# A change to a kernel

A Trainium2 kernel in raw Bass for eight cores. Each change is traced through the code before it is run; then its result is given, and at the end why.

## The inputs

From the reference program:

~~~python
D_MODEL = 1024
BATCH = 8
SEQ = 2048
DEPTH = 1
DEC_BATCH = 128
DEC_SEQ = 8
PAST_LEN = 16384
POOL_WINDOWS = (2, 4, 8, 16)
N_POOL_GROUPS = len(POOL_WINDOWS)
POOL_GROUP = D_MODEL // 8
D_POOL = N_POOL_GROUPS * POOL_GROUP
POOL_BUF = max(POOL_WINDOWS) - 1
HEAD_DIM = 128
D_HGRN = D_MODEL
N_HEADS = D_HGRN // HEAD_DIM
CHUNK = 64
D_FF = ((8 * D_MODEL // 3 + 255) // 256) * 256
D_IN = D_POOL + 4 * D_HGRN + 2 * D_MODEL
ALPHA = (2.0 * DEPTH) ** 0.25
BETA = (8.0 * DEPTH) ** -0.25
LN_EPS = 1e-5
RMS_EPS = 1e-6
def setup_inputs(seed: int = 0) -> dict:
    key = jax.random.key(seed)
    ks = jax.random.split(key, 24)
    nrm = lambda k, shape, s: jax.random.normal(k, shape, jnp.float32) * s
    Dl = DEPTH
    return {
        "x_prompt": nrm(ks[0], (BATCH, SEQ, D_MODEL), 1.0),
        "x_sample": nrm(ks[1], (DEC_BATCH, DEC_SEQ, D_MODEL), 1.0),
        "state_pool": nrm(ks[2], (Dl, DEC_BATCH, POOL_BUF, D_POOL), 1.0),
        "state_hgrn": nrm(ks[3], (Dl, DEC_BATCH, N_HEADS, HEAD_DIM, HEAD_DIM), 0.5),
        "c_prompt": nrm(ks[4], (BATCH, D_MODEL), 1.0),
        "c_sample": nrm(ks[5], (DEC_BATCH, D_MODEL), 1.0),
        "w_ada": nrm(ks[6], (Dl, D_MODEL, 6 * D_MODEL), 0.5 * D_MODEL ** -0.5),
        "b_ada": nrm(ks[7], (Dl, 6 * D_MODEL), 0.01),
        "w_in": nrm(ks[8], (Dl, D_MODEL, D_IN), D_MODEL ** -0.5),
        "w_pool_grp": nrm(ks[9], (Dl, N_POOL_GROUPS, POOL_GROUP, POOL_GROUP), POOL_GROUP ** -0.5),
        "pool_scale": 1.0 + nrm(ks[10], (Dl, D_POOL), 0.1),
        "lb_logits": nrm(ks[11], (Dl + 1, D_HGRN), 0.1),
        "hgrn_norm_w": 1.0 + nrm(ks[12], (Dl, D_HGRN), 0.1),
        "w_a": nrm(ks[13], (Dl, D_POOL, D_MODEL), BETA * D_POOL ** -0.5),
        "w_b": nrm(ks[14], (Dl, D_HGRN, D_MODEL), BETA * D_HGRN ** -0.5),
        "w_out": nrm(ks[15], (Dl, D_MODEL, D_MODEL), BETA * D_MODEL ** -0.5),
        "ln1_g": 1.0 + nrm(ks[16], (Dl, D_MODEL), 0.1),
        "ln1_b": nrm(ks[17], (Dl, D_MODEL), 0.01),
        "w_gate": nrm(ks[18], (Dl, D_MODEL, D_FF), D_MODEL ** -0.5),
        "w_up": nrm(ks[19], (Dl, D_MODEL, D_FF), D_MODEL ** -0.5),
        "w_down": nrm(ks[20], (Dl, D_FF, D_MODEL), BETA * D_FF ** -0.5),
        "ln2_g": 1.0 + nrm(ks[21], (Dl, D_MODEL), 0.1),
        "ln2_b": nrm(ks[22], (Dl, D_MODEL), 0.01),
    }
~~~

## The kernel

This version passes the check below. Parts that the changes do not touch are left out, as marked.

~~~python
import numpy as np
from contextlib import ExitStack
import concourse.bass as bass
import concourse.mybir as mybir
from concourse.bass_utils import run_bass_kernel_spmd
F32 = mybir.dt.float32
BF16 = mybir.dt.bfloat16
I32 = mybir.dt.int32
AF = mybir.ActivationFunctionType
ALU = mybir.AluOpType
ALPHA = 2.0 ** 0.25
LN_EPS = 1e-5
# ... lines 13 to 15 left out
NT = 2176
NWB = 6
NSTG = 3
NCONS = 1104
TILES = [(0, 512), (512, 512), (1024, 512), (1536, 512), (2048, 128)]
def build_nc():
    nc = bass.Bass("TRN2", target_bir_lowering=False)
    din = lambda n, s: nc.dram_tensor(n, list(s), F32, kind="ExternalInput").ap()
    dout = lambda n, s: nc.dram_tensor(n, list(s), F32, kind="ExternalOutput").ap()
# ... lines 25 to 37 left out
    d_spT = din("spT", [128, 4, 16, 15])
    d_shg = din("shg", [16, 8, 128, 128])
    o_yT = dout("yT", [128, 8, NT])
    o_zpp = dout("zpp", [128, 4, 15])
# ... lines 42 to 46 left out
    with es:
        ARENA_F = 53200
        arena = es.enter_context(nc.sbuf_tensor("arena", [128, ARENA_F], F32))
        apos = [0]
        def carve_at(off, nel, dt):
            nb = nel * (2 if dt == BF16 else 4)
            assert off % 4 == 0 and off + nb <= ARENA_F * 4, "arena overflow"
            a = arena[:, off // 4:(off + nb + 3) // 4]
            return a.bitcast(BF16)[:, :nel] if dt == BF16 else a
        def carve(nel, dt):
            off = apos[0]
            apos[0] += (nel * (2 if dt == BF16 else 4) + 63) // 64 * 64
            return carve_at(off, nel, dt)
        v3 = lambda a, n0: a.rearrange("p (a b) -> p a b", a=n0)
        s3 = lambda a: a.rearrange("p (a b) -> p a b", a=16)
        CONS = carve(NCONS, F32)
        SMALL = carve(64, F32)
# ... lines 64 to 71 left out
        WPG = v3(carve(512, BF16), 4)
        Z32 = carve(128, F32)
# ... lines 74 to 76 left out
        WBF = [carve(2048, BF16) for _ in range(NWB)]
# ... lines 78 to 81 left out
        UT = v3(carve(8 * NT, BF16), 8)
        HT = UT
        yhg_off = apos[0]
        YHG = v3(carve(8 * NT, BF16), 8)
# ... lines 86 to 106 left out
        SBF = [v3(carve(8 * 128, BF16), 8) for _ in range(3)]
        NHP = [carve(128, F32) for _ in range(2)]
        RS = [carve(17, F32) for _ in range(2)]
# ... lines 110 to 112 left out
        RSB = [v3(carve(36, BF16), 2) for _ in range(2)]
        h_end = apos[0]
        XIN = [v3(carve_at(yhg_off + i * 16384, 4096, F32), 8) for i in range(2)]
        WPGS = carve_at(yhg_off, 512, F32)
        apos[0] = g_off
# ... lines 118 to 136 stand in the diff
        TS1 = carve_at(x2_off + 12288 + 8192, 1024, F32)
        late_off = yhg_off + 64 * 1024
        AT, S_off = [], late_off + 12 * 1024
        for u in range(22):
            row = []
            for ti in range(4):
                if u >= 6:
                    off = yhg_off + (16 * ti + u - 6) * 1024
                elif u >= 4:
                    off = late_off + (4 + 2 * ti + u - 4) * 1024
                elif ti == 3:
# ... lines 148 to 157 left out
        WD = [carve_at(x2_off + 12288 + i * 2816, 1408, BF16) for i in range(4)]
# ... lines 159 to 168 left out
        INVC = v3(CONS[:, 400:464], 4)
        E64, E8 = CONS[:, 464:976], CONS[:, 976:1104]
        PSC = SMALL[:, 0:4]
# ... lines 172 to 174 left out
        PS = [es.enter_context(nc.psum_tensor("PS%d" % i, [128, 512], F32)) for i in range(8)]
# ... lines 176 to 179 left out
        units, UI = [], {}
# ... lines 181 to 212 left out
        wslot = lambda w: WBF[w % NWB] if w < wd0 else WD[w - wd0]
        HJ = [(h, t) for h in range(8) for t in range(5)]
        NJ = len(HJ)
# ... lines 216 to 232 left out
        def ring(kind, i, sem, v):
            RI[(kind, i)] = len(RO)
            RO.append((kind, i))
            RC.append((sem, v))
# ... lines 237 to 241 left out
        for it in range(NJ + LAGY + 1):
# ... lines 243 to 251 left out
            if it < NJ and it % 5 == 4:
# ... lines 253 to 255 left out
        freed = {}
        for i in range(24):
            freed[UI[("ada", i)]] = ("mod", i + 1)
        for h in range(8):
            freed[UI[("q", h)]] = ("pg", 5 * h + 5)
# ... lines 261 to 269 stand in the diff
        FO += [(u, ti) for u in (2, 3) for ti in range(3)] + [(u, 3) for u in range(4)] + [(u, 4) for u in range(4)]
        FSTEP = {}
        for f, o in enumerate((19, 22, 27, 30, 40, 40, 41, 42, 43, 44, 45, 46, 47, 48, 49, 50)):
            FSTEP.setdefault(o, []).append(f)
# ... lines 274 to 277 left out
        FPREV, before = [], {}
        for f in range(110):
            FPREV.append(before.get(FSET[f]))
            before[FSET[f]] = f
            freed[UI[("gu", FO[f][0])]] = ("ff", 2 * f + 2)
        names = ["cst", "sml", "ctl", "bad", "wpl", "setup", "sct", "wpgc", "co", "mod", "modt", "modx", "cast", "xi0", "xi1", "u", "us",
                 "pf", "pq", "pg", "pv", "ktt", "att", "kv", "po", "rs", "rb",
                 "th", "fa", "qs", "kc", "sg", "os", "vt", "sb", "s0b", "np",
                 "pp", "rr", "rp", "kt", "qd", "qx", "am", "st", "sa", "t1", "nv", "y", "rsc",
                 "q2", "vx", "s0p", "s0l", "s0s", "nps",
                 "z", "zc", "za", "mt", "yp", "ypa", "zs", "zsl", "zpo", "zso", "dv",
                 "mg", "ta", "tm", "mrg", "out", "xo", "rbq", "lns", "lnv", "lnc", "lnb", "lnm", "lnx", "ht", "xa", "xsp",
                 "xr0", "xr1", "xr2", "ff", "fs", "at", "dn", "xd", "xl0", "xl1", "xl2", "xl3", "xl4", "yl", "yst"]
        names += ["stg%d" % i for i in range(NSTG)]
        s = {n: es.enter_context(nc.semaphore(n)) for n in names}
        LAGS = {0: (3, 6, 4, 7), 1: (1, 3, 2, 4)}
        def ln_steps(which, kind):
            lp, lb, ls, lq = LAGS[which]
            at = {}
            for ti in range(5):
                if kind == "pair":
                    for k in range(8):
                        at.setdefault(8 * ti + k + lp, []).append(("pair", ti, k))
                    at.setdefault(8 * ti + 7 + lb, []).append(("bcast", ti, 0))
# ... lines 302 to 313 left out
        def _(e):
            def unit_ready(w):
                e.wait_ge(s["cast"], w + 1)
# ... lines 317 to 322 left out
            def mm8(out, wv, col, act, c0, n, sem, kc=8):
                for k in range(kc):
                    i = e.matmul(out, lhsT=wv[:, k, col:col + 128], rhs=act[:, k, c0:c0 + n], start=k == 0, stop=k == kc - 1)
                i.then_inc(sem, 1)
            def mods(i):
# ... lines 328 to 330 left out
                bk = rbank("mod", i)
# ... lines 332 to 335 left out
            def scores(i):
# ... lines 337 to 339 left out
                if i:
                    e.wait_ge(s["kc"], i)
# ... lines 342 to 354 left out
            def states(i):
                h, t = HJ[i]
                e.wait_ge(s["kc"], i + 1)
                e.wait_ge(s["vt"], i + 1)
                if i:
                    e.wait_ge(s["st"], ST0[i])
                    if h:
                        e.wait_ge(s["sa"], 4 * h)
# ... lines 363 to 366 left out
                else:
                    e.wait_ge(s["vx"], h + 1)
                    for g in range(4):
                        if g >= 2:
                            e.wait_ge(s["sa"], 4 * h + g - 1)
                        e.matmul(PS[5 + g % 2][:, :], lhsT=KTT[g * 32:(g + 1) * 32, 0, :], rhs=VX[g * 32:(g + 1) * 32, :, :],
                                 start=True, stop=True).then_inc(s["kv"], 1)
            def outs(i):
# ... lines 375 to 377 left out
                if i:
                    e.wait_ge(s["t1"], i)
                    e.wait_ge(s["os"], i)
# ... lines 381 to 397 left out
            def sums(i):
                nt = TILES[HJ[i][1]][1] // 128
                e.wait_ge(s["os"], i + 1)
# ... lines 401 to 405 left out
            def spread(i):
                h, t = HJ[i]
                nt = TILES[t][1] // 128
                bk = rbank("rb", i)
                e.wait_ge(s["nv"], 15 * (h + 1))
                for ti in range(nt):
# ... lines 412 to 417 stand in the diff
                mods(i)
            def decay_in(i):
                h, t = HJ[i]
                c0, n = TILES[t]
                bk = rbank("f", i)
                unit_ready(UI[("q", h)])
                if h == 0:
                    e.wait_ge(s["u"], t + 1)
                mm8(bk[:, :n], v3(wslot(UI[("q", h)]), 8), 128, UT, c0, n, s["pf"])
            decay_in(0)
            for it in range(NJ + LAGY + 1):
# ... lines 429 to 440 left out
                if i < NJ:
                    bk = rbank("g", i)
# ... lines 443 to 446 left out
                if i < NJ:
                    bk = rbank("v", i)
                    for ti in range(n // 128):
                        for k in range(8):
                            m = e.matmul(bk[:, ti * 128:(ti + 1) * 128], lhsT=UT[:, k, c0 + ti * 128:c0 + (ti + 1) * 128], rhs=vo[:, k, 0:128], start=k == 0, stop=k == 7)
                    m.then_inc(s["pv"], 1)
                if 0 <= it - 2 < NJ:
                    sums(it - 2)
                if 0 <= it - LAGY < NJ:
                    spread(it - LAGY)
# ... lines 457 to 496 stand in the diff
                if kind == "pair":
                    m = 8 * c + k
                    ring_ = RBD if which else RBQ
                    if k == 0 and c:
                        e.wait_ge(s["lnv"], c)
                    for z_ in range(2):
                        e.wait_ge(s["rbq"], 2 * m + 1 + z_)
                        for tt in range(nt):
                            i = e.matmul(PS[4][:, 4 * z_ + tt:4 * z_ + tt + 1], lhsT=ring_[2 * (m % 4) + z_][:, tt * 128:(tt + 1) * 128], rhs=ONESB[:, 0:1], start=k == 0 and z_ == 0 and tt == 0, stop=k == 7 and z_ == 1 and tt == nt - 1)
# ... lines 506 to 527 left out
            e.wait_ge(s["mrg"], 40)
# ... lines 529 to 562 left out
        def _(e):
            done = [0]
            def cast_to(w1):
                while done[0] <= min(w1, NU - 1):
                    w = done[0]
                    done[0] += 1
                    nel = units[w][1]
                    e.wait_ge(s["stg%d" % stg_slot[w]], 16 * stg_cnt[w])
                    if NWB <= w < wd0:
                        sem, v = freed[w - NWB]
                        e.wait_ge(s[sem], v)
                    if w >= wd0 + 4:
                        e.wait_ge(s["ff"], 220)
                    e.activation(out=wslot(w)[:, :nel], in_=STG[stg_slot[w]][:, :nel], func=AF.Copy).then_inc(s["cast"], 1)
            def copy_kt(i):
# ... lines 578 to 582 left out
                e.activation(out=KTT[:, :nt, :], in_=pkb[:, :nt, :], func=AF.Copy).then_inc(s["kc"], 1)
            def squares(i):
# ... lines 585 to 588 left out
                e.activation(out=OSQ[:, :n], in_=PS[7][:, :n], func=AF.Square).then_inc(s["os"], 1)
            def state_copies(i):
                h, t = HJ[i]
                if t < 4:
                    for z_ in range(2):
                        e.wait_ge(s["st"], ST0[i] + 4 * z_ + 4)
                        if i >= 2:
                            e.wait_ge(s["po"], i - 1)
                        e.activation(out=SBF[NP[i] % 3][:, 4 * z_:4 * z_ + 4, :], in_=SH[:, 4 * z_:4 * z_ + 4, :], func=AF.Copy).then_inc(s["sb"], 1)
                    if t == 3:
                        if h >= 2:
                            e.wait_ge(s["nps"], 16 * (h - 1))
                        e.activation(out=NHP[h % 2], in_=SH[:, 7, :], func=AF.Identity, scale=C1[:, h:h + 1]).then_inc(s["np"], 1)
            e.wait_ge(s["wpl"], 16)
            e.activation(out=WPG, in_=v3(WPGS, 4), func=AF.Copy).then_inc(s["wpgc"], 1)
# ... lines 604 to 606 left out
            e.activation(out=TMP8, in_=TMP8, func=AF.Tanh, scale=0.5).then_inc(s["sct"], 1)
# ... lines 608 to 610 left out
            def decay_f(i):
# ... lines 612 to 616 left out
                e.activation(out=FA[i % 2][:, :n], in_=PS[RI[("f", i)] % NRING][:, :n], func=AF.Tanh, scale=0.5).then_inc(s["th"], 1)
# ... lines 618 to 620 left out
                e.activation(out=FF[i % 2][:, :n], in_=FA[i % 2][:, :n], func=AF.Identity, scale=C1[:, h:h + 1], bias=C0[:, h:h + 1]).then_inc(s["fa"], 1)
            decay_f(0)
            for it in range(NJ + 2):
# ... lines 624 to 646 left out
                if i < NJ:
# ... lines 648 to 652 left out
                    e.activation(out=VT[i % 3][:, :n // 128, :], in_=v3(PS[RI[("v", i)] % NRING][:, :n], n // 128), func=AF.Copy, scale=-1.0).then_inc(s["vt"], 1)
                    if t == 3:
                        e.wait_ge(s["s0l"], 16 * (h + 1))
                        if h:
                            e.wait_ge(s["po"], 5 * h)
# ... lines 658 to 694 stand in the diff
                X = XD[ti] if which else XR[ti % 3]
                if kind == "pair":
                    m = 8 * c + k
# ... lines 698 to 701 left out
                    e.activation(out=ring_[2 * (m % 4)][:, :n], in_=X[:, k, :n], func=AF.Copy).then_inc(s["rbq"], 1)
# ... lines 703 to 705 left out
                for kk in (2 * k, 2 * k + 1):
                    if which:
                        e.activation(out=X[:, kk, :n], in_=X[:, kk, :n], func=AF.Identity, scale=LG2[:, kk:kk + 1], bias=LB2[:, kk:kk + 1]).then_inc(s["yl"], 1)
                    elif ti < 4:
                        e.activation(out=HT[:, kk, TILES[ti][0]:TILES[ti][0] + n], in_=X[:, kk, :n], func=AF.Identity, scale=GS[:, kk:kk + 1], bias=BS[:, kk:kk + 1]).then_inc(s["ht"], 1)
            def gate(f):
                n = TILES[FO[f][1]][1]
                e.wait_ge(s["ff"], 2 * f + 1)
                if f >= 2:
# ... lines 715 to 721 stand in the diff
                for part in steps.get(o, []):
                    ln_part(0, part)
                if o in (2, 4):
                    cast_to(UI[("gu", o // 2 - 1)])
                if o == 39:
                    cast_to(UI[("gu", 3)])
                if o in (41, 43):
                    cast_to(UI[("gu", o // 2 - 16)])
# ... lines 730 to 744 left out
        def _(e):
            TT = lambda out, in0, in1, op: e.tensor_tensor(out=out, in0=in0, in1=in1, op=op)
            STT = lambda out, in0, sc, in1, op0, op1: e.scalar_tensor_tensor(out=out, in0=in0, scalar=sc, in1=in1, op0=op0, op1=op1)
# ... lines 748 to 752 left out
            def seq(i):
                i.then_inc(s["dv"], 1)
                nseq[0] += 1
            def seq_wait():
                e.wait_ge(s["dv"], nseq[0])
            def mods(i):
                e.wait_ge(s["mod"], i + 1)
                TT(MODT[:, 2 * i:2 * i + 2, :], v3(PS[RI[("mod", i)] % NRING][:, 0:34], 2), BADAT[:, 2 * i:2 * i + 2].unsqueeze(2).to_broadcast([128, 2, 17]), ALU.add).then_inc(s["modt"], 1)
            def phase1(t):
# ... lines 762 to 768 left out
                else:
                    xs = X[:, :, 0:128]
                    seq(TT(x8(xs), x8(xs), mrow8(8), ALU.mult))
                    seq_wait()
                    TT(x8(UT[:, :, c0:c0 + n]), x8(xs), mrow8(0), ALU.add).then_inc(s["u"], 1)
            def mask(i):
# ... lines 775 to 781 left out
                TT(AM[i % 2][:, :nt, :], v3(PS[3][:, :n], nt), MK.unsqueeze(1).to_broadcast([128, nt, 128]), ALU.mult).then_inc(s["am"], 1)
            def decay(i):
# ... lines 784 to 789 left out
                if i >= 2:
                    e.wait_ge(s["st"], ST0[i - 1])
# ... lines 792 to 804 left out
                STT(QD[i % 3][:, :n], QS[i % 2][:, :n], C1[:, h:h + 1], P[:, :n], ALU.mult, ALU.mult).then_inc(s["qd"], 1)
# ... lines 806 to 808 left out
                STT(KT[i % 2][:, :n], FA[i % 2][:, :n], -1.0, RR[:, :n], ALU.add, ALU.mult).then_inc(s["kt"], 1)
                if t == 4:
                    if h:
                        e.wait_ge(s["po"], i - 4)
                    TT(QX, QS[i % 2][:, :n], P[:, :n], ALU.mult).then_inc(s["qx"], 1)
            def states(i):
                h, t = HJ[i]
                if t < 4:
                    e.wait_ge(s["kv"], KV0[i] + 8)
                    for c in range(8):
                        if ST0[i] + c:
                            e.wait_ge(s["st"], ST0[i] + c)
# ... lines 821 to 825 left out
                        STT(SH[:, c, :], src, PP[i % 2][:, c * 64 + 63:c * 64 + 64], PS[5 + c % 2][:, (c // 2) * 128:(c // 2 + 1) * 128], ALU.mult, ALU.add).then_inc(s["st"], 1)
# ... lines 827 to 832 left out
            def gated(i):
# ... lines 834 to 837 left out
                STT(T1[h % 2][:, c0:c0 + n], PS[7][:, :n], NW2[:, h:h + 1], SG[i % 3][:, :n], ALU.mult, ALU.mult).then_inc(s["t1"], 1)
            def row_sums(i):
# ... lines 840 to 842 left out
                TS(RS[h % 2][:, 4 * t:4 * t + nt], PS[4][:, 256:256 + nt], 128.0 * RMS_EPS, None, ALU.add).then_inc(s["rsc"], 1)
            def rsqrt_head(h):
# ... lines 845 to 850 left out
                TS(RY.bitcast(I32), RY.bitcast(I32), -1, 0x5f3759df, ALU.mult, ALU.add).then_inc(nw, 1)
# ... lines 852 to 855 left out
                for _ in range(3):
                    e.wait_ge(nw, v)
                    TT(RT, RY, RY, ALU.mult).then_inc(nw, 1)
                    yield
                    e.wait_ge(nw, v + 1)
                    TT(RT, RT, RH, ALU.mult).then_inc(nw, 1)
                    yield
                    e.wait_ge(nw, v + 2)
                    STT(RY, RT, 1.5, RY, ALU.add, ALU.mult).then_inc(nw, 1)
# ... lines 865 to 872 left out
                TT(RT, RY, B[:, 0, 0:17], ALU.subtract).then_inc(nw, 1)
# ... lines 874 to 877 left out
            def normed(i):
# ... lines 879 to 882 left out
                TT(YHG[:, h, c0:c0 + n], T1[h % 2][:, c0:c0 + n], PS[RI[("rb", i)] % NRING][:, :n], ALU.mult).then_inc(s["y"], 1)
# ... lines 884 to 888 left out
            e.memset(Z32, 0.0).then_inc(s["setup"], 1)
# ... lines 890 to 893 left out
            TT(TMP8, SMALL[:, 4:12], SMALL[:, 12:20], ALU.subtract).then_inc(s["co"], 1)
            e.wait_ge(s["sct"], 2)
            TS(C0, TMP8, 0.25, 0.75, ALU.mult, ALU.add).then_inc(s["co"], 1)
            TS(C1, TMP8, -0.25, 0.25, ALU.mult, ALU.add).then_inc(s["co"], 1)
# ... lines 898 to 902 left out
            TS(MODT[:, 8:16, :], MODT[:, 8:16, :], 1.0, None, ALU.add).then_inc(s["modx"], 1)
# ... lines 904 to 931 left out
            TS(MODT[:, 32:40, :], MODT[:, 32:40, :], 1.0, None, ALU.add).then_inc(s["modx"], 1)
# ... lines 933 to 936 left out
            TT(gcol(GS), gcol(LG1), MODT[:, 32:40, 0:1], ALU.mult).then_inc(s["modx"], 1)
            seq(TT(gcol(BS), gcol(LB1), MODT[:, 32:40, 0:1], ALU.mult))
            seq_wait()
            TT(gcol(BS), gcol(BS), MODT[:, 24:32, 0:1], ALU.add).then_inc(s["modx"], 1)
            e.wait_ge(s["y"], NJ)
            e.wait_ge(s["sb"], SB0[NJ])
# ... lines 943 to 995 stand in the diff
                nt = n // 128
                X = XD[ti] if which else XR[ti % 3]
                mean, rstd = LNC[:, 0:nt], LNC[:, 4:4 + nt]
                msq, var, hx, lo = [LNC[:, 8 + 8 * a_:8 + 8 * a_ + nt] for a_ in range(4)]
                if kind == "small":
                    e.wait_ge(s["lns"], 8 * c + 8)
                    seq(TS(mean, PS[4][:, 0:nt], 1.0 / 1024, None, ALU.mult))
                    seq_wait()
                    seq(TT(msq, mean, mean, ALU.mult))
                    seq_wait()
                    STT(var, PS[4][:, 4:4 + nt], 1.0 / 1024, msq, ALU.mult, ALU.subtract).then_inc(s["lnv"], 1)
                    e.wait_ge(s["lnv"], c + 1)
                    seq(TS(var, var, EPS2, None, ALU.add))
                    seq_wait()
                    seq(TS(rstd.bitcast(I32), var.bitcast(I32), 1, None, ALU.arith_shift_right))
                    seq_wait()
                    seq(TS(rstd.bitcast(I32), rstd.bitcast(I32), -1, 0x5f3759df, ALU.mult, ALU.add))
                    seq(TS(hx, var, -0.5, None, ALU.mult))
                    for _ in range(3):
                        seq_wait()
                        seq(TT(msq, rstd, rstd, ALU.mult))
                        seq_wait()
                        seq(TT(msq, msq, hx, ALU.mult))
                        seq_wait()
                        seq(STT(rstd, msq, 1.5, rstd, ALU.add, ALU.mult))
                    seq_wait()
# ... lines 1022 to 1025 left out
                    seq_wait()
                    seq(TT(L, V, SPL[:, 0, :], ALU.subtract))
                    seq_wait()
                    seq(e.tensor_copy(out=SPL[:, 1, :], in_=L))
                    seq_wait()
                    seq(TT(L, L, SPL[:, 1, :], ALU.subtract))
                    seq_wait()
# ... lines 1033 to 1037 left out
                TT(xs, xs, PS[6][:, :n].unsqueeze(1).to_broadcast([128, 2, n]), ALU.subtract).then_inc(s["lnm"], 1)
                e.wait_ge(s["lnm"], 4 * c + q + 1)
                TT(xs, xs, PS[7][:, :n].unsqueeze(1).to_broadcast([128, 2, n]), ALU.mult).then_inc(s["lnx"], 1)
                if which == 0 and ti == 4 and q == 3:
# ... lines 1042 to 1045 left out
                    seq_wait()
                    TT(x8(HT[:, :, 2048:2176]), x8(T8), mrow8(24), ALU.add).then_inc(s["ht"], 8)
            def evict(which, o):
# ... lines 1049 to 1058 left out
                if ti < 4:
                    STT(X[:, j, :n], PS[o % (4 if which else 2)][:, :n], mcol(pk + j), X[:, j, :n], ALU.mult, ALU.add).then_inc(sem, 1)
                else:
# ... lines 1062 to 1065 left out
                    seq_wait()
                    TT(X[:, j, :n], t_, X[:, j, :n], ALU.add).then_inc(sem, 1)
            LNTS = Z32
            e.wait_ge(s["modx"], 6)
            e.wait_ge(s["mrg"], 40)
            def gate_mul(f):
# ... lines 1072 to 1075 left out
                TT(AT[u][ti], TF[f % 2][:, :n], PS[2 * FSET[f] + 1][:, :n], ALU.mult).then_inc(s["at"], 1)
# ... lines 1077 to 1095 left out
        def _(e):
            for i in range(NJ):
# ... lines 1098 to 1115 left out
                else:
                    if t < 2:
                        w = UI[("ada", 8 + 2 * h + t)]
                    else:
                        w = UI[("qv"[t - 2], h + 1)] if h < 7 else UI[("pool", t - 2)]
                    sem, v = freed[w - NWB]
                    e.wait_ge(s["stg%d" % stg_slot[w]], 16 * stg_cnt[w])
# ... lines 1123 to 1132 stand in the diff
                for k in range(8):
                    e.wait_ge(s["lnx"], 4 * ti + k // 2 + 1)
                    if ti < 4:
                        e.wait_ge(s["ht"], 8 * ti + k + 1)
                    e.tensor_scalar(out=X[:, k, :n], in0=X[:, k, :n], scalar1=LG1[:, k:k + 1], scalar2=LB1[:, k:k + 1], op0=ALU.mult, op1=ALU.add).then_inc(s["xa"], 1)
        @block.sync
        def _(e):
            issued = [0]
            def load_to(w1):
                while issued[0] <= min(w1, NU - 1):
                    w = issued[0]
                    issued[0] += 1
                    src, nel = units[w]
                    if last_in[w] is not None:
                        e.wait_ge(s["cast"], last_in[w] + 1)
                    e.dma_start(out=STG[stg_slot[w]][:, :nel], in_=src).then_inc(s["stg%d" % stg_slot[w]], 16)
# ... lines 1149 to 1153 left out
            def head_out(h):
                e.wait_ge(s["np"], h + 1)
                e.dma_start(out=o_nhp[h], in_=NHP[h % 2]).then_inc(s["nps"], 16)
                e.wait_ge(s["sa"], 4 * h + 4)
                e.dma_start(out=o_nhs[:, h].rearrange("n k v -> k n v"), in_=S0).then_inc(s["s0s"], 16)
# ... lines 1159 to 1171 left out
            for h in range(8):
                if h:
                    head_out(h - 1)
                    e.wait_ge(s["s0s"], 16 * h)
                else:
                    load_xin(4)
                e.dma_start(out=S0, in_=d_shg[:, h].rearrange("n k v -> k n v")).then_inc(s["s0l"], 16)
                load_to(UI[("q", h + 2)] if h < 6 else (UI[("pool", 0)] if h == 6 else UI[("ma", 0)]))
# ... lines 1180 to 1191 stand in the diff
                e.dma_start(out=XR[ti % 3][:, :, 0:n], in_=d_xT[:, :, c0:c0 + n]).then_inc(s["xr%d" % (ti % 3)], 16)
            def spill(ti):
                c0, n = TILES[ti]
# ... lines 1195 to 1198 left out
            e.wait_ge(s["mg"], 160)
# ... lines 1200 to 1228 left out
            e.wait_ge(s["s0s"], 16 * 8)
            e.wait_ge(s["zpo"], 64)
            e.wait_ge(s["zso"], 64)
# ... lines 1232 to 1238 left out
def prep_inputs(x_prompt, x_sample, state_pool, state_hgrn, c_prompt, c_sample,
# ... lines 1240 to 1245 left out
    w_pool_grp, pool_scale, lb_logits, hgrn_norm_w = f(w_pool_grp)[0], f(pool_scale)[0], f(lb_logits), f(hgrn_norm_w)[0]
# ... lines 1247 to 1283 left out
    for g in range(4):
        wdw = 2 << g
# ... lines 1286 to 1328 left out
~~~

## The check

Each version is built for the chip and then run in the instruction-level simulator with its race detector on. The run must end, and the outputs must be finite and agree with the reference within bounds. A version can fail by a data race, a semaphore race, a deadlock, NaN or inf, wrong values, a read of memory that it has not written, or a refusal by the build. The simulator fills memory that was never written with NaN and refuses most reads of bytes that still belong to an earlier tile.

## Change 1, to the kernel above

~~~diff
--- before.py
+++ after.py
@@ -118,19 +118,18 @@
         YPOOL = v3(carve(4 * NT, BF16), 4)
         mrg_off = apos[0]
         MRG = v3(carve(8 * NT, BF16), 8)
-        PA, PB = [carve_at(mrg_off + i * 8448, 2064, F32) for i in range(2)]
+        TB = [carve_at(mrg_off + (4 + 2 * j) * 2 * NT, NT, F32) for j in range(2)]
         m_off = apos[0]
-        ZP = [carve(2064, F32) for _ in range(2)]
-        MT = [carve(NT, BF16) for _ in range(2)]
+        TA = [carve(512, F32) for _ in range(4)]
+        tm_off = apos[0]
+        ZP = [carve(528, F32) for _ in range(3)]
+        PA, PB = [carve(528, F32) for _ in range(2)]
+        MT = [carve(512, BF16) for _ in range(4)]
         ZPS = [v3(carve(16 * 24, F32), 16) for _ in range(2)]
-        PAS = v3(carve_at(mrg_off + 2 * 8448, 16 * 24, F32), 16)
-        PBS = v3(carve_at(mrg_off + 2 * 8448 + 1536, 16 * 24, F32), 16)
-        T16 = carve_at(mrg_off + 2 * 8448 + 3072, 16, F32)
+        PAS, PBS = [v3(carve(16 * 24, F32), 16) for _ in range(2)]
+        T16 = carve(16, F32)
         m_end = apos[0]
-        apos[0] = m_off
-        TA = [carve(512, F32) for _ in range(4)]
-        TM = [carve(512, F32) for _ in range(2)]
-        m_end = max(m_end, apos[0])
+        TM = [carve_at(tm_off + i * 2048, 512, F32) for i in range(4)]
         x2_off = mrg_off + 34816
         XR = [v3(carve_at(yhg_off, 4096, F32), 8), v3(carve_at(yhg_off + 16384, 4096, F32), 8), v3(carve_at(g_off, 4096, F32), 8)]
         RBQ = [carve_at(x2_off + 12288 + i * 1024, 512, BF16) for i in range(8)]
@@ -261,9 +260,24 @@
             freed[UI[("v", h)]] = ("pv", 5 * h + 5)
         for i in range(2):
             freed[UI[("pool", i)]] = ("z", 10 * (i + 1))
-        for j in range(8):
-            freed[UI[("ma", j)]] = ("mg", 4 * 5 * (j + 1))
-            freed[UI[("mb", j)]] = ("mg", 4 * 5 * (j + 1))
+        HQ = [("b", j, ti) for j in range(2) for ti in range(5)] + [("a", j, ti) for j in range(2) for ti in range(5)]
+        HQ += [(ab, j, ti) for j in range(2, 8) for ti in range(5) for ab in "ab"]
+        HX = {key: x for x, key in enumerate(HQ)}
+        HPAIR = [[(0, 1), (2, 7)][x % 2] for x in range(10)] + [[(0, 1), (2, 3), (4, 5), (6, 7)][x % 4] for x in range(10, 80)]
+        for x, (ab, j, ti) in enumerate(HQ):
+            freed[UI[("m" + ab, j)]] = ("mg", 2 * x + 2)
+        zb = [("z", q) for q in range(8)] + [("h", 0), ("z", 8), ("z", 9), ("z", 10), ("h", 1), ("z", 11), ("z", 12), ("h", 2), ("z", 13)]
+        zb += [("z", 14), ("z", 15), ("h", 3), ("z", 16), ("h", 4), ("z", 17), ("h", 5), ("z", 18), ("z", 19)] + [("h", x) for x in range(6, 10)]
+        ZB, ypos = [], {zb.index(("z", min(19, y + 4 + y // 10))): y for y in range(13)}
+        ypos.update({zb.index(("z", 19)): 13, zb.index(("h", 6)): 14, zb.index(("h", 7)): 16, zb.index(("h", 8)): 17, zb.index(("h", 9)): 19})
+        yn = 0
+        for k, st in enumerate(zb):
+            ZB.append(st)
+            while k in ypos and yn <= ypos[k]:
+                ZB.append(("y", yn))
+                yn += 1
+        assert yn == 20
+        NZD = 4
         for u in range(4):
             freed[UI[("wo", u)]] = ("out", 40)
         FO = [(u, ti) for ti in range(2) for u in range(2)] + [(0, 2), (1, 2)]
@@ -412,6 +426,36 @@
                     for q in range(2):
                         m = e.matmul(bk[:, ti * 128:(ti + 1) * 128], lhsT=RSB[h % 2][:, q, 4 * t + ti:4 * t + ti + 1].to_broadcast([128, 128]), rhs=IDB, start=q == 0, stop=q == 1)
                 m.then_inc(s["rb"], 1)
+            def pool_in(q):
+                g, (c0, n) = q // 5, TILES[q % 5]
+                w = UI[("pool", g // 2)]
+                unit_ready(w)
+                if q < 2:
+                    e.wait_ge(s["sa"], 32)
+                else:
+                    e.wait_ge(s["za"], q - 1)
+                mm8(PS[5 + q % 2][:, :n], v3(wslot(w), 8), (g % 2) * 128, UT, c0, n, s["z"])
+            def pool_out(y):
+                g, (c0, n) = y // 5, TILES[y % 5]
+                e.wait_ge(s["mt"], y + 1)
+                if y >= 2:
+                    e.wait_ge(s["ypa"], y - 1)
+                e.matmul(PS[3 + y % 2][:, :n], lhsT=WPG[:, g, :], rhs=MT[y % 4][:, :n], start=True, stop=True).then_inc(s["yp"], 1)
+            def half(x):
+                ab, j, ti = HQ[x]
+                c0, n = TILES[ti]
+                bp, bg = HPAIR[x]
+                before = [y for y in range(x) if set(HPAIR[y]) & {bp, bg}]
+                if before:
+                    e.wait_ge(s["tm"], before[-1] + 1)
+                unit_ready(UI[("m" + ab, j)])
+                u = wslot(UI[("m" + ab, j)])
+                if ab == "a":
+                    mm8(PS[bp][:, :n], v3(u[:, 0:512], 4), 0, YPOOL, c0, n, s["mg"], kc=4)
+                    mm8(PS[bg][:, :n], v3(u[:, 512:1536], 8), 0, UT, c0, n, s["mg"])
+                else:
+                    mm8(PS[bp][:, :n], v3(u[:, 0:1024], 8), 0, YHG, c0, n, s["mg"])
+                    mm8(PS[bg][:, :n], v3(u[:, 1024:2048], 8), 0, UT, c0, n, s["mg"])
             e.wait_ge(s["setup"], 5)
             e.wait_ge(s["sct"], 1)
             for i in range(8):
@@ -457,40 +501,22 @@
                 if i < NJ and t == 4:
                     mods(8 + 2 * h)
                     mods(9 + 2 * h)
-            e.wait_ge(s["y"], NJ)
+                if NJ + 2 <= it < NJ + 2 + NZD:
+                    pool_in(it - NJ - 2)
             e.wait_ge(s["modt"], 24)
-            def mix(g):
-                for ti, (c0, n) in enumerate(TILES):
-                    y = 5 * g + ti
-                    e.wait_ge(s["mt"], y + 1)
-                    if y >= 4:
-                        e.wait_ge(s["ypa"], y - 3)
-                    e.matmul(PS[4 + y % 4][:, :n], lhsT=WPG[:, g, :], rhs=MT[g % 2][:, c0:c0 + n], start=True, stop=True).then_inc(s["yp"], 1)
-            for g in range(4):
-                w = UI[("pool", g // 2)]
-                unit_ready(w)
-                pw = v3(wslot(w), 8)
-                for ti, (c0, n) in enumerate(TILES):
-                    q = 5 * g + ti
-                    if q >= 4:
-                        e.wait_ge(s["za"], q - 3)
-                    mm8(PS[q % 4][:, :n], pw, (g % 2) * 128, UT, c0, n, s["z"])
-                if g:
-                    mix(g - 1)
-            mix(3)
+            for kind, x in ZB:
+                if kind == "z" and x >= NZD:
+                    pool_in(x)
+                elif kind == "y":
+                    pool_out(x)
+                elif kind == "h":
+                    if x == 0:
+                        e.wait_ge(s["y"], NJ)
+                    half(x)
             e.wait_ge(s["za"], 20)
             e.wait_ge(s["ypa"], 20)
-            for m in range(40):
-                j, (c0, n) = m // 5, TILES[m % 5]
-                bk = 4 * (m % 2)
-                if m >= 2:
-                    e.wait_ge(s["tm"], 2 * m - 2)
-                unit_ready(UI[("mb", j)])
-                ua, ub = wslot(UI[("ma", j)]), wslot(UI[("mb", j)])
-                mm8(PS[bk][:, :n], v3(ua[:, 0:512], 4), 0, YPOOL, c0, n, s["mg"], kc=4)
-                mm8(PS[bk + 1][:, :n], v3(ua[:, 512:1536], 8), 0, UT, c0, n, s["mg"])
-                mm8(PS[bk + 2][:, :n], v3(ub[:, 0:1024], 8), 0, YHG, c0, n, s["mg"])
-                mm8(PS[bk + 3][:, :n], v3(ub[:, 1024:2048], 8), 0, UT, c0, n, s["mg"])
+            for x in range(10, 80):
+                half(x)
             def ln_part(which, part):
                 kind, ti, k = part
                 c, nt = 5 * which + ti, TILES[ti][1] // 128
@@ -658,37 +684,53 @@
                         e.activation(out=S0B, in_=S0, func=AF.Copy).then_inc(s["s0b"], 1)
             done[0] = UI[("ma", 0)]
             e.wait_ge(s["cast"], UI[("ma", 0)])
-            cast_to(UI[("mb", 0)])
-            for g in range(4):
-                for ti, (c0, n) in enumerate(TILES):
-                    q = 5 * g + ti
+            cast_to(UI[("ma", 0)])
+            def pool_evict(q):
+                g, ti = q // 5, q % 5
+                n = TILES[ti][1]
+                zi = 4 * g + ti
+                if ti < 4:
+                    if zi >= 3:
+                        e.wait_ge(s["mt"], 5 * ((zi - 3) // 4) + (zi - 3) % 4 + 1)
+                        if zi % 4 == 2:
+                            e.wait_ge(s["zpo"], 16 * ((zi - 3) // 4 + 1))
+                    hist = ZP[(zi - 1) % 3][:, 512:528] if ti else Z32[:, 0:16]
+                    if ti:
+                        e.wait_ge(s["za"], q)
+                    e.activation(out=ZP[zi % 3][:, 0:16], in_=hist, func=AF.Copy).then_inc(s["zc"], 1)
                     e.wait_ge(s["z"], q + 1)
-                    if ti < 4:
-                        if ti == 0:
-                            e.wait_ge(s["zc"], g + 1)
-                        e.activation(out=ZP[g % 2][:, 16 + c0:16 + c0 + n], in_=PS[q % 4][:, :n], func=AF.Copy).then_inc(s["za"], 1)
-                    else:
-                        e.wait_ge(s["zsl"], 16 * (g + 1))
-                        e.activation(out=ZPS[g % 2][:, :, 16:24], in_=s3(PS[q % 4][:, 0:128]), func=AF.Copy).then_inc(s["za"], 1)
-                for gg in ([g - 1] if g else []) + ([3] if g == 3 else []):
-                    for ti, (c0, n) in enumerate(TILES):
-                        y = 5 * gg + ti
-                        e.wait_ge(s["yp"], y + 1)
-                        e.activation(out=YPOOL[:, gg, c0:c0 + n], in_=PS[4 + y % 4][:, :n], func=AF.Identity, scale=PSC[:, gg:gg + 1]).then_inc(s["ypa"], 1)
-            e.wait_ge(s["mt"], 20)
-            e.wait_ge(s["zpo"], 64)
-            e.wait_ge(s["zso"], 64)
-            e.wait_ge(s["yp"], 20)
-            for m in range(40):
-                j, (c0, n) = m // 5, TILES[m % 5]
-                bk = 4 * (m % 2)
-                for z_ in range(2):
-                    e.wait_ge(s["mg"], 4 * m + 2 + 2 * z_)
-                    if m >= 2:
-                        e.wait_ge(s["tm"], 2 * (m - 2) + 1 + z_)
-                    e.activation(out=TA[2 * (m % 2) + z_][:, :n], in_=PS[bk + 1 + 2 * z_][:, :n], func=AF.Tanh, scale=0.5).then_inc(s["ta"], 1)
-                if m % 5 in (1, 3):
-                    cast_to(UI[("ma" if m % 5 == 1 else "mb", j + 1)] if j < 7 else UI[("wo", 1 + 2 * (m % 5 == 3))])
+                    e.activation(out=ZP[zi % 3][:, 16:16 + n], in_=PS[5 + q % 2][:, :n], func=AF.Copy).then_inc(s["za"], 1)
+                else:
+                    e.wait_ge(s["z"], q + 1)
+                    e.wait_ge(s["zsl"], 16 * (g + 1))
+                    e.activation(out=ZPS[g % 2][:, :, 16:24], in_=s3(PS[5 + q % 2][:, 0:128]), func=AF.Copy).then_inc(s["za"], 1)
+            def pool_scale(y):
+                g, (c0, n) = y // 5, TILES[y % 5]
+                e.wait_ge(s["yp"], y + 1)
+                e.activation(out=YPOOL[:, g, c0:c0 + n], in_=PS[3 + y % 2][:, :n], func=AF.Identity, scale=PSC[:, g:g + 1]).then_inc(s["ypa"], 1)
+            def half(x):
+                n = TILES[HQ[x][2]][1]
+                e.wait_ge(s["mg"], 2 * x + 2)
+                if x >= 4:
+                    e.wait_ge(s["tm"], x - 3)
+                e.activation(out=TA[x % 4][:, :n], in_=PS[HPAIR[x][1]][:, :n], func=AF.Tanh, scale=0.5).then_inc(s["ta"], 1)
+            e.wait_ge(s["os"], NJ)
+            for k, (kind, x) in enumerate(ZB):
+                if kind == "z":
+                    pool_evict(x)
+                    if x in (2, 4, 6):
+                        cast_to(UI[("mb", 0)] + x // 2 - 1)
+                elif kind == "y":
+                    pool_scale(x)
+                else:
+                    half(x)
+            for x in range(10, 80):
+                half(x)
+                ab, j, ti = HQ[x]
+                if x in (11, 13):
+                    cast_to(UI[("ma", 2)] + (x == 13))
+                if j >= 2 and ab == "a" and ti in (1, 3):
+                    cast_to(UI[("ma" if ti == 1 else "mb", j + 1)] if j < 7 else UI[("wo", 1 + 2 * (ti == 3))])
             def ln_part(which, part):
                 kind, ti, k = part
                 c, n = 5 * which + ti, TILES[ti][1]
@@ -715,7 +757,6 @@
                     e.wait_ge(s["at"], f - 1)
                 e.activation(out=TF[f % 2][:, :n], in_=PS[2 * FSET[f]][:, :n], func=AF.Silu).then_inc(s["fs"], 1)
             e.wait_ge(s["mrg"], 40)
-            e.wait_ge(s["mg"], 160)
             e.wait_ge(s["modx"], 6)
             steps = ln_steps(0, "act")
             for o in range(51):
@@ -943,53 +984,64 @@
             e.wait_ge(s["np"], 8)
             e.wait_ge(s["nps"], 16 * 8)
             e.wait_ge(s["s0s"], 16 * 8)
-            for g in range(4):
+            for i in range(2):
+                e.memset(ZPS[i], 0.0).then_inc(s["zs"], 1)
+            def pool_windows(y):
+                g, ti = y // 5, y % 5
+                n = TILES[ti][1]
                 wdw = 2 << g
-                Z, ZS = ZP[g % 2], ZPS[g % 2]
-                if g >= 2:
-                    e.wait_ge(s["zso"], 16 * (g - 1))
-                    e.wait_ge(s["zpo"], 16 * (g - 1))
-                    e.wait_ge(s["mt"], 5 * (g - 1))
-                e.memset(ZS, 0.0).then_inc(s["zs"], 1)
-                e.memset(Z[:, 0:16], 0.0).then_inc(s["zc"], 1)
-                e.wait_ge(s["za"], 5 * g + 4)
-                e.wait_ge(s["zc"], g + 1)
-                cur = Z
+                e.wait_ge(s["za"], y + 1)
+                M = MT[y % 4]
+                cur = ZPS[g % 2] if ti == 4 else ZP[(4 * g + ti) % 3]
+                Z = cur
                 for j in range(g + 1):
                     sh = 1 << j
-                    nx = PA if j % 2 == 0 else PB
-                    seq_wait()
-                    if g and j == 0:
-                        e.wait_ge(s["mt"], 5 * g)
-                    seq(TT(nx[:, 2 * sh - 1:2064], cur[:, 2 * sh - 1:2064], cur[:, sh - 1:2064 - sh], ALU.add))
+                    if ti == 4:
+                        nx = PAS if j % 2 == 0 else PBS
+                        seq_wait()
+                        seq(TT(nx[:, :, 2 * sh - 1:24], cur[:, :, 2 * sh - 1:24], cur[:, :, sh - 1:24 - sh], ALU.add))
+                    else:
+                        nx = PA if j % 2 == 0 else PB
+                        seq_wait()
+                        if j == 0 and y:
+                            e.wait_ge(s["mt"], y)
+                        seq(TT(nx[:, 2 * sh - 1:528], cur[:, 2 * sh - 1:528], cur[:, sh - 1:528 - sh], ALU.add))
                     cur = nx
                 seq_wait()
-                if g >= 2:
-                    e.wait_ge(s["yp"], 5 * (g - 1))
-                seq(STT(MT[g % 2][:, 0:2048], cur[:, 16:2064], 1.0 / wdw, Z[:, 16:2064], ALU.mult, ALU.subtract))
-                seq(TT(T16, cur[:, 16:32], INVC[:, g, :], ALU.mult))
-                seq_wait()
-                TT(MT[g % 2][:, 0:16], T16, Z[:, 16:32], ALU.subtract).then_inc(s["mt"], 4)
-                cur = ZS
-                e.wait_ge(s["za"], 5 * g + 5)
-                for j in range(g + 1):
-                    sh = 1 << j
-                    nx = PAS if j % 2 == 0 else PBS
+                if y >= 4:
+                    e.wait_ge(s["yp"], y - 3)
+                if ti == 4:
+                    STT(s3(M[:, 0:128]), cur[:, :, 16:24], 1.0 / wdw, Z[:, :, 16:24], ALU.mult, ALU.subtract).then_inc(s["mt"], 1)
+                    return
+                i = STT(M, cur[:, 16:528], 1.0 / wdw, Z[:, 16:528], ALU.mult, ALU.subtract)
+                if ti == 0:
+                    seq(i)
+                    seq(TT(T16, cur[:, 16:32], INVC[:, g, :], ALU.mult))
                     seq_wait()
-                    seq(TT(nx[:, :, 2 * sh - 1:24], cur[:, :, 2 * sh - 1:24], cur[:, :, sh - 1:24 - sh], ALU.add))
-                    cur = nx
-                seq_wait()
-                STT(s3(MT[g % 2][:, 2048:2176]), cur[:, :, 16:24], 1.0 / wdw, ZS[:, :, 16:24], ALU.mult, ALU.subtract).then_inc(s["mt"], 1)
+                    i = TT(M[:, 0:16], T16, Z[:, 16:32], ALU.subtract)
+                i.then_inc(s["mt"], 1)
+            def half(x):
+                ab, j, ti = HQ[x]
+                c0, n = TILES[ti]
+                e.wait_ge(s["ta"], x + 1)
+                e.wait_ge(s["mg"], 2 * x + 2)
+                out = TB[j][:, c0:c0 + n] if x < 10 else TM[x % 4][:, :n]
+                if 10 <= x < 20:
+                    if x >= 14:
+                        e.wait_ge(s["mrg"], x - 13)
+                elif x >= 20:
+                    e.wait_ge(s["mrg"], 8 + x - 20 if x < 24 else 10 + (x - 24) // 2 + 1)
+                STT(out, TA[x % 4][:, :n], 1.0, PS[HPAIR[x][0]][:, :n], ALU.add, ALU.mult).then_inc(s["tm"], 1)
+            for kind, x in ZB:
+                if kind == "y":
+                    continue
+                if kind == "z":
+                    pool_windows(x)
+                else:
+                    half(x)
             e.wait_ge(s["mt"], 20)
-            for m in range(40):
-                j, (c0, n) = m // 5, TILES[m % 5]
-                bk = 4 * (m % 2)
-                for z_ in range(2):
-                    e.wait_ge(s["ta"], 2 * m + 1 + z_)
-                    e.wait_ge(s["mg"], 4 * m + 1 + 2 * z_)
-                    if m:
-                        e.wait_ge(s["mrg"], m)
-                    STT(TM[z_][:, :n], TA[2 * (m % 2) + z_][:, :n], 1.0, PS[bk + 2 * z_][:, :n], ALU.add, ALU.mult).then_inc(s["tm"], 1)
+            for x in range(10, 80):
+                half(x)
             def ln_part(which, part):
                 kind, ti, q = part
                 c, n = 5 * which + ti, TILES[ti][1]
@@ -1123,10 +1175,16 @@
                     e.wait_ge(s["cast"], w)
                     e.wait_ge(s[sem], v)
                     e.tensor_copy(out=wslot(w), in_=STG[stg_slot[w]]).then_inc(s["cast"], 1)
-            for m in range(40):
-                j, (c0, n) = m // 5, TILES[m % 5]
-                e.wait_ge(s["tm"], 2 * m + 2)
-                e.tensor_tensor(out=MRG[:, j, c0:c0 + n], in0=TM[0][:, :n], in1=TM[1][:, :n], op=ALU.add).then_inc(s["mrg"], 1)
+            e.wait_ge(s["s0s"], 16 * 8)
+            for x in range(10, 80):
+                ab, j, ti = HQ[x]
+                c0, n = TILES[ti]
+                if j < 2:
+                    e.wait_ge(s["tm"], x + 1)
+                    e.tensor_tensor(out=MRG[:, j, c0:c0 + n], in0=TM[x % 4][:, :n], in1=TB[j][:, c0:c0 + n], op=ALU.add).then_inc(s["mrg"], 1)
+                elif ab == "b":
+                    e.wait_ge(s["tm"], x + 1)
+                    e.tensor_tensor(out=MRG[:, j, c0:c0 + n], in0=TM[(x - 1) % 4][:, :n], in1=TM[x % 4][:, :n], op=ALU.add).then_inc(s["mrg"], 1)
             for ti in range(5):
                 n = TILES[ti][1]
                 X = XR[ti % 3]
@@ -1180,12 +1238,21 @@
             head_out(7)
             load_to(UI[("mb", 1)])
             e.wait_ge(s["s0s"], 16 * 8)
+            def load_hist(g):
+                e.dma_start(out=ZPS[g % 2][:, :, 1:16], in_=d_spT[:, g]).then_inc(s["zsl"], 16)
+            e.wait_ge(s["zs"], 2)
+            load_hist(0)
+            load_hist(1)
             for g in range(4):
-                e.wait_ge(s["zs"], g + 1)
-                e.dma_start(out=ZPS[g % 2][:, :, 1:16], in_=d_spT[:, g]).then_inc(s["zsl"], 16)
+                e.wait_ge(s["za"], 5 * g + 4)
+                e.dma_start(out=o_zpp[:, g, :], in_=ZP[(4 * g + 3) % 3][:, 513:528]).then_inc(s["zpo"], 16)
                 e.wait_ge(s["za"], 5 * g + 5)
-                e.dma_start(out=o_zpp[:, g, :], in_=ZP[g % 2][:, 2049:2064]).then_inc(s["zpo"], 16)
                 e.dma_start(out=o_zps[:, g], in_=ZPS[g % 2][:, :, 9:24]).then_inc(s["zso"], 16)
+                if g < 2:
+                    e.wait_ge(s["zso"], 16 * (g + 1))
+                    e.wait_ge(s["mt"], 5 * g + 5)
+                    load_hist(g + 2)
+                    load_to(UI[("mb", 1)] + g)
             load_to(UI[("gu", 1)])
             def load_xr(ti):
                 c0, n = TILES[ti]
~~~

### Trace

1. The diff, hunk by hunk.
 - Layout: `PA, PB, ZP, MT, ZPS, PAS, PBS, T16` become small buffers after `MRG`; new `TB` at `mrg_off + (4+2j)*2*NT`; `TA` 4 x 2048 B; `TM` (4) aliases `tm_off`, over `ZP`.
 - Schedule: `HQ`, `HPAIR`, `ZB`, `ypos`, `freed` for `ma`/`mb` on `mg`.
 - PE: `pool_in` on PS5/6, `pool_out` on PS3/4, `half` on the HPAIR banks; NZD=4 pool_ins move into the main loop tail.
 - ACT: `pool_evict`, `pool_scale`, `half`, new `cast_to` points.
 - DVE: `pool_windows`, `half`. Pool: the `mrg` adds. SP: history loads, stores, `load_to`.

2. Layout in bytes. MRG is 8*2176*2 = 34816 B; row j occupies 4352 B. TB[0] starts at row 4 and covers 8704 B (rows 4,5); TB[1] covers rows 6,7. MRG rows 4..7 are written at j>=4, after every j<2 add on the same Pool queue. `TM` spans 8192 B from `tm_off`; ZP is 3*2112 = 6336, PA starts at 6336, PB at 8448. So TM covers the ZP slots and PA's first 1856 B. m region: 8192+6336+4224+4096+3072+3072+64 = 29056 B, against the former 2*8256+2*4352+3072 = 28288 B. Growth is 768 B; the region below arena end cannot be totalled from the printed lines.

3. ZB by hand. zb indices: z0..z7 at 0-7, h0 8, z8 9, z9 10, z10 11, h1 12, z11 13, z12 14, h2 15, z13 16, z14 17, z15 18, h3 19, z16 20, h4 21, z17 22, h5 23, z18 24, z19 25, h6..h9 26-29. `ypos`: y0→z4, y1→z5, y2→z6, y3→z7, y4→z8, y5→z9, y6→z10, y7→z11, y8→z12, y9→z13, y10→z15, y11→z16, y12→z17. Then z19:13, h6:14, h7:16, h8:17, h9:19. The entry y12 appears at z17; z18 carries none; the total is 20, so the assert holds.

4. Does the PE wait on something later in its own order? pool_in(q) needs za>=q-1, meaning evict q-2. pool_out(y) needs mt y+1, so z(y) issued: yes, earlier. pool_out(y) needs `ypa >= y-1`, ACT's scale of y-2. On ACT, evict of zi needs `mt` of window zi-3. zi=3 (q3): mt>=1. zi=4 (q5): zi-3=1, mt>=2. zi=7 (q8): zi-3=4, mt>=6. These precede by DVE order: window 5 needs za>=6, earlier than q8. DVE window y needs yp>=y-3, the pool_out of y-4. For window 8 it needs yp 5, y4, which stands after z8 on the PE; fine since y4 needs mt 5. Window 14 needs y10, placed after z15. Does z15 on PE need anything past window 14? z15 needs za>=14, evict q13; evict q13 (zi=11) needs zi-3=8 → mt 5*2+0+1=11, window 10, which needs y6 after z10. Evict 15 (zi 12): zi-3=9 → mt 12, window 11 needs yp 8, y7. PE y10 needs mt 11. Window 15 needs yp 12 (y11, after z16); z16 needs za 15 (evict q14, with zsl 48), ok. ACT's scale y10 follows evict 15, no inversion. Window 18 needs yp 15, y14, placed after h6 on PE. y14 needs mt 15, fine. y13 and y14 need ypa 12, 13 in ACT order. ACT evict 19 needs z20 and zsl 64. Window 19 needs yp 16, y15, after h7.

5. Halves in that range. PE half x waits tm of the last half sharing a bank: x=2 waits tm 1; x=1 uses (2,7), none before. h6 waits tm 5 (h4): DVE h4 stands after z16 and before z17. z16 needs yp 13, y12, after z17 on PE; h4 on PE stands before. PE y12, after z17, needs mt 13. PE z17 needs za 16, evict q15. PE h5 (after y12) waits tm 4 (h3): DVE h3 stands after z15, needing y11. Good. PE z18: za 17, evict q16. ACT evict q16 stands after h3's tanh; zi=13 → mt of zi-3=10: 5*2+2+1=13. Scale y11 follows. ACT h4: tm>=1. ACT evict q18 (zi 15): zi-3=12 → mt 16, window 15, needs y11; and zpo since zi%4 is 3, no. zi=14 (q17): zi-3=11, 5*2+3+1=14, zpo>=48. PE h7 waits tm 6, DVE h5 after z17, which needs yp 14, y13, after z19. PE z19 needs za 18, evict 17; y13 then needs mt 14. h6 needs tm 5. PE y14 and y15,y16 come after; DVE z17 needs y13 only. PE h7 precedes y15, fine. DVE z19 needs yp 16: y15 after h7. h7 needs tm 6 (h5), on DVE before z18. h8 needs tm 7: h6 on DVE stands after z19. OK: PE y15,y16 precede h8; y16 needs mt 17. y18,y19 after h9 need mt 20 and ypa. h9 needs tm 8. No cycle.

6. Cycles through SP. load_hist(2) waits zso 16, mt 5. The next g=1 iteration waits za 9 and 10; evict 9 uses ZPS[1], loaded. load_to(mb1+0) at g=0 has been issued already; `load_to(mb1+1)` at g=1 loads (ma,2), whatever follows; it waits on `cast` of the previous staging occupant. With NSTG=3, unit mb1+1's slot was mb0's (order ma0,mb0,ma1,mb1,ma2 apparently). ACT casts: `cast_to(UI mb0 + x//2 -1)` at x=2,4,6 casts mb0, ma1, mb1. Casts are gated by `freed[w-NWB]`; freed pool0 is z>=10. If ma1 or mb1 (w) minus 6 is pool0, ACT at evict 6 would wait for z 10 while PE z8 needs za 7. Units order: the tail loads are q,v,…; `UI["qv"]`, pool0, pool1, ma0, mb0, ma1, mb1. With w-6: pool0 precedes mb1 by 5, if pool units are adjacent to ma0. That makes mb1-6 the last ada/v unit, and ma2-6 = pool0, mb2-6 = pool1. Those are cast at x=11,13 after all pools. The unit list is left out, but this matches load_to(ma0), load_to(mb1).

7. Loads after mb1+1. `load_to(UI[("gu",1)])` follows and runs through everything; loads wait on cast progress. ma2's load at g=1 waits cast of its prior slot occupant (ma1), cast at evict 4: fine. zpp stores g=2: evict 17 needs zpo 48, issued at za 14 on SP; SP at g=1 is past. g=1's load_hist(3) waits mt 10, zso 32: reachable before evict 19. load_hist(2) needed for evict 14. Good.

8. Casts later: x=11 casts ma2, needing freed pool0 z 10; x=13 mb2. j>=2 ti=1: x for ab "a": casts ma(j+1), freed[w-6]=ma(j-2): `mg` 2*HX+2 for loop-last key ti=4 (j=0: x=14 → mg 30). All increments are PE's, in order. For ma3 at j=2 (x=22): freed ma0, mg 30. mb3 frees mb0, mg 10. At j=3 ma4 needs ma1, x=19, mg 40; j=4 ma5 needs ma2, x=28, mg 58, reached. At (a,2,ti1) x=22 no future dependence. For wo 1 at j=7: w-6 among earlier units (mb5); wo0 at w-6 = ma5, x last 58, fine. Is unit ma3 needed by PE only at x=30; cast at 22. Good.

9. Bank handover from head phase. pool_in(0) on PS5 waits sa 32: the KV readers. States t<4 read PS5/6 before; sa of head 7 is last on DVE in-order. pool_in(1), PS6 same. What of PS6 readers elsewhere: none in the printed region. pool_in placement it=NJ+2..NJ+5 requires LAGY>=5 or the loop range to reach it; `range(NJ+LAGY+1)`. LAGY's line is left out; if short, z's with x<4 would never issue and hang. `spread(it-LAGY)` in head h waits nv 15*(h+1), and head-end rsqrt needs many yields, so a value of at least 5 is plausible. PE pool_in(2),(3) inside the loop wait za 1,2, from ACT, which first waits `os` NJ: fine. But ACT's evict 0 and 1 need no DVE; evict(3) is not waited until z5.

10. DVE between: does DVE finish its head loop before windows while PE's spread needs nv and DVE's normed needs rb? pool_in(3) needs za 2, ACT only. ACT evicts 0,1 write ZP, which overlays what? Old ZP sat at m_off too; the new ACT writes occur before `y` NJ. Region `m_off` begins after MRG, past g_off: this arena could alias head buffers G-region (`apos[0]=g_off` reset). Formerly ZP writes needed `zc`, a DVE memset issued after y>=NJ, sb, np, nps, s0s waits. Now ACT's first zc copy waits only `os` NJ and `cast`. Aliased head-phase buffers are those from g_off to h_end: `SBF, NHP, RS, RSB, T1…`. ZP lies at g_off + YPOOL 17408 + MRG 34816 + 8192 = g_off+60416. Which head buffers sit there? Lines 86-106 hold them, left out; the late ones printed are SBF (3*2048), NHP, RS, RSB. Buffers still live after os 40 include RSB, RS, T1, RB temps, S0 being stored, NHP, SG.

11. Size estimate of visible names: T1 2 x 4352 or 8704, S0 and S0B, SH 4096, VX, QX, S0 = 16*128*4 = 8192, VT 3x1024, SG 3x2048, QS, FA, FF 2x2048 each, P, PP, RR, KT, QD, AM. TM formerly at about g_off+60416 too, and `ZP` at g_off+52224. The sum is around 75-80 KB, so ZP at 60-67 KB lands inside the head region. Late users after ACT's os 40 include T1 (read by normed until y 40), NHP DMA, RSB, S0 DMA. The exact owner of bytes 60416-66752 is in omitted lines; the author's separate `tm_off` placement and `TA` first (written only after h0, gated by y NJ) suggests ZP was aimed at dead bytes.

12. Zero history: `Z32[:,0:16]` is memset at setup; LNTS uses it later. `zc` copies of hist and za copy write disjoint ranges, and DVE's za wait: za follows zc on the same ACT queue, strict FIFO, yet DVE reads ZP[0:16] waiting only za. Does za's increment imply zc's completion? For a same-engine in-order queue the increments of the same engine complete in order; the Trainium skill's PSUM page says ScalarE queues are strict FIFO, and its VectorE page warns of same-engine read-after-write visibility, which `za >= q` covers for hist. With ti>0, hist reads the previous ZP written by evict q-1, covered by za q.

13. WAR on ZP: evict waits mt of window zi-3; but the hist read of ZP[(zi-1)%3] by ACT itself before evict zi+2 is covered by ACT's own `za >= q` waits. zpp store reads zi=4g+3, overwritten at zi=4g+6, which is %4==2: zpo wait 16*((zi-3)//4+1) = 16(g+1). Closed. ZPS WAR: load_hist(g+2) waits zso and mt; evict 4 of g+2 waits zsl 16(g+3). zsl is raised by load_hist(0) and (1) both in flight on one semaphore: evict q=4 waits `zsl >= 16` while two DMAs, each adding 16, are outstanding. The Trainium skill's DMA page says two DMAs in flight sharing one semaphore can let a wait pass early.

14. Is that pair truly unordered? load_hist(0) and load_hist(1) are issued back to back with no wait between, and ACT waits zsl>=16 before writing ZPS[0][:,:,16:24] and window 4 reads it. DVE window 4 waits za 5 only, so ZPS[0] columns 1:16 rest on zsl 16. Both DMAs have ti 0..3 evictions of time, but the wait can be met by either's increments. Compare the earlier code: DMA g+1 waited za 5g+5, which implied zsl, so one was in flight. The passing code's xi0/xi1, xr0..2, stg0..2 each use separate semaphores per slot, and `zpo` and `zso` increments are single in flight? zpo g is issued, then g+1 after za 5(g+1)+4 with no zpo wait: g=0 and g=1 zpo stores — zso wait at g<2 orders zso; zpo 16 is waited by evict zi=6 (q7), before store g=1 needs za 9, so ordered. For zpo g=2,3: evict 17 waits 48 before za 19. So that design is careful elsewhere and bare at zsl. zso g=2, g=3: only waited at 64, the total.

15. Others, briefly. TM over ZP: half x=10 on DVE follows window 19 and `mt` 20, but zpp store of g=3 reads ZP[15%3=0] bytes 0-2112, overlapping TM[0] and TM[1]. The removed ACT `zpo 64` wait went; x=10 writes TM[10%4=2] (4096..), x=12 writes TM[0]. No zpo 64 wait is on DVE's path; the store is issued after za 19 by SP, and TM[0] is written after mt 20, h6..h9 and two halves. Nothing printed orders the DMA's read ahead of the DVE write at x=12: DVE waits ta, mg, and mrg only from x=14. ACT evict waits reach zpo 48 only. So an unordered DMA read and DVE write of the same SBUF bytes stands (513:528 of ZP[0] is bytes 2052-2112, which lies in TM[1], written at x=13: tile (a,0,3), n=512, bytes 2048-4096). The overlap is exact.

16. Weighing: step 13's shared `zsl` is a semaphore race on every schedule, met first, at the start of the pool phase (evict q=4). Step 15's SBUF race comes later, at x=13, also unguarded in print. The early ZP write over head bytes (step 10) stays open. The forecast is a failure, first by the `zsl` wait that either history load's increments can meet.

Verdict before the run: it fails with a semaphore race (chance of passing: 6 in 100).

### Result

The version failed with a semaphore race.

~~~text
SemaphoreRace: Activation (I-11902) waits for semaphore $163 zsl >= 16, which can be met by SP (I-17602) (incremented it to 16) and also by SP (I-17603) (incremented it to 32): on hardware the wait may pass after either.
~~~

## Trying a fix

Steps 13 and 14 found it: Activation I-11902 is likely evict 4's `zsl >= 16`; SP I-17602 and I-17603 are likely the adjacent loads. Each later load needs its predecessor's full count. Step 15's unguarded final `zpo` and `zso` stores need the dropped waits before `TM`.

~~~diff
--- before.py
+++ after.py
@@ -1041,4 +1041,6 @@
                     half(x)
             e.wait_ge(s["mt"], 20)
+            e.wait_ge(s["zpo"], 64)
+            e.wait_ge(s["zso"], 64)
             for x in range(10, 80):
                 half(x)
@@ -1240,4 +1242,6 @@
             e.wait_ge(s["s0s"], 16 * 8)
             def load_hist(g):
+                if g:
+                    e.wait_ge(s["zsl"], 16 * g)
                 e.dma_start(out=ZPS[g % 2][:, :, 1:16], in_=d_spT[:, g]).then_inc(s["zsl"], 16)
             e.wait_ge(s["zs"], 2)
~~~

SP now issues each history load after the previous one has added all 16, so every `zsl` threshold has one meaning. The Vector waits order the last stores before `TM` and before later users released by `mrg`. Those stores need only `za` 19 and 20, already due before window 19, so no cycle is added. The early `ZP` writes over head bytes and the left-out later aliases remain the main risk. Chance of passing: 73 in 100.

The patched version passed the check.

The pass confirms that the chained `zsl` waits end the reported race; the patched version was not run on a chip. It cures the fault but adds more order than needed: SP holds `load_hist(1)` until the first load has landed, so the two no longer overlap. A semaphore per `ZPS` slot would do. Step 15 names the `zpo` store but not `zso`; by the printed offsets `TS1` and `WD[3]` lie over part of `ZPS`, but the lines that would show whether their first writes need the `zso` wait are left out. The Vector wait for `zso` was not tested alone.

## Why change 1 failed

The deciding rule: an increment that a wait does not count, but that can also meet it, must be ordered after that wait, or after the increments that the wait does count. For the wait `zsl >= 16`, the increments of `load_hist(1)` were ordered after neither. Before the change, SP waited for `za` 5g+5 ahead of the next load, and ACT reached that count only after its own `zsl` wait.

A chip could be harmed: columns 1:16 of `ZPS[0]` could still be the memset zeros when the window sums and the `o_zps` store read them (not run).

The trace in hindsight. The forecast was right. Steps 13 and 14 decided it.

Step 15 is false in "bytes 0-2112, overlapping TM[0] and TM[1]" and in naming the write at x=12. The store reads columns 513:528, bytes 2052-2112, which lie in `TM[1]` alone, first written at x=13. Its second fault is otherwise sound by the printed lines, but no run showed it; in the patched version `e.wait_ge(s["zpo"], 64)` precedes x=10.

Step 9's "none in the printed region" is false: the halves on banks (6, 7) and the layer-norm code read `PS[6]`, though only after the pool phase. Step 6 names the wrong blocker for its supposed stall: the cast follows `pool_evict(6)`, which already gives z8 its `za` 7, so z9, which needs `za` 8, would be held.

Step 7's "(ma1)" contradicts step 6's "mb0"; the slot lines are left out. Steps 6 to 8 guess the unit order, step 9 the size of `LAGY`, and steps 10 and 11 the owner of the aliased bytes. The pass settles these doubts for the simulator only.

To carry over. When a change lets a DMA be issued before an earlier DMA on the same semaphore is known to have landed, check every wait for an intermediate count: the later increments must be ordered after that wait or after the increments that it counts. When buffers are re-aliased, check that outgoing DMA reads finish before the new tenant's first write.
